# A change to a kernel

A Trainium2 kernel in raw Bass. Each change is traced through the code before it is run; then its result is given, and at the end why.

## The inputs

From the reference program:

~~~python
D_MODEL = 1024
BATCH = 1
SEQ = 256
DEPTH = 2
MEM_LEN = 256
CHUNK = 64
Q_BLOCK = 128
ROPE_THETA = 10000.0
EPS = 1e-6
NEG_BIG = -1e30
DIFF_HEADS = 8
DIFF_HD = 64
DIFF_VD = 2 * DIFF_HD
DIFF_W = DIFF_HEADS * DIFF_VD
LRU_W = D_MODEL
LRU_BLOCKS = 8
LRU_BW = LRU_W // LRU_BLOCKS
CONV_W = 4
RG_C = 8.0
XATTN_HEADS = 4
XATTN_HD = D_MODEL // XATTN_HEADS
XATTN_W = XATTN_HEADS * XATTN_HD
N_BRANCH = 3
D_FF = 4 * D_MODEL
IN_SPLITS = (
    2 * DIFF_HEADS * DIFF_HD,
    2 * DIFF_HEADS * DIFF_HD,
    DIFF_W,
    LRU_W,
    LRU_W,
    XATTN_W,
    N_BRANCH * D_MODEL,
)
N_IN = sum(IN_SPLITS)
DEPTH_2 = 1
HEAD_DIM = 64
N_SB = 4
N_MOBA = 4
N_FOX = 4
N_DSA = 4
BRANCH_W = 4 * HEAD_DIM
N_BRANCH_2 = 4
MOBA_BLOCK = 256
MOBA_TOPK = 3
MOBA_Q_CHUNK = 32
DSA_TOPK = 256
IDX_HEADS = 8
IDX_DIM = 32
T5_BUCKETS = 32
T5_MAX_DIST = 128
D_FF_2 = 2816
CONV_W_2 = 3
RMS_EPS = 1e-6
NEG_BIG_2 = -1e30
P_IN = int(sum(IN_SIZES))
_drawn_inputs = setup_inputs
def setup_inputs(seed=0):
    out = dict(first_inputs(seed))
    for name, value in second_inputs(seed + 1).items():
        if name != "x":
            out[name + "_2"] = value
    return out
def setup_inputs(seed=0):
    import zlib
    import numpy as np
    out = dict(_drawn_inputs(seed))
    spreads = {}
    factors = {'norm_mem': 5.793,
     'rg_ba': 5.621,
     'rg_bi': 2.695,
     'norm_mix_g_2': 6.228,
     'norm_ffn_g_2': 7.435,
     'norm_final_g_2': 8.051,
     'fox_b_f_2': 8.0,
     'conv_b_2': 28.933}
    for name, (base, spread) in spreads.items():
        noise = np.random.default_rng([zlib.crc32(name.encode()), seed]).standard_normal(out[name].shape)
        drawn = base * np.exp(spread * noise) if base else spread * noise
        out[name] = __import__('jax').numpy.asarray(drawn.astype(out[name].dtype))
    for name, factor in factors.items():
        out[name] = (out[name] * factor).astype(out[name].dtype)
    return out
~~~

## The kernel

This version passes the check below. Parts that the changes do not touch are left out, as marked.

~~~python
import math
from contextlib import ExitStack
import numpy as np
import concourse.bass as bass
from concourse import mybir
from concourse.alu_op_type import AluOpType as ALU
ACT = mybir.ActivationFunctionType
AX = mybir.AxisListType
F32 = mybir.dt.float32
F32R = mybir.dt.float32r
BF16 = mybir.dt.bfloat16
P = 128
D = 1024
S = 256
DEPTH = 2
KC = D // P
TB = S // P
EPS = 1e-6
NEG = -1e30
TILE = 2048
RAW, HI, LO = 4, 4, 2
A_HEADS, A_HD = 8, 64
X_HEADS, X_HD = 4, 256
A_FF = 4 * D
A_UP = A_FF // 256
B_FF = 2816
B_UP = B_FF // 256
# ... lines 28 to 33 left out
T_GM, T_PM, T_GA, T_PA, T_GL, T_PL, T_OUT = 32, 36, 40, 44, 48, 52, 56
T_UP = 60
A_TILES = T_UP + 2 * A_UP
# ... lines 37 to 39 left out
T2_OUT = T2_GATE + 4 * 5
T2_FFN = T2_OUT + 4
B_TILES = T2_FFN + 3 * B_UP
N_TILES = DEPTH * A_TILES + B_TILES
# ... lines 44 to 50 stand in the diff
def _columns(*sizes):
# ... lines 52 to 56 left out
PA, _na = _columns(("mix_pre", 8), ("mlp_pre", 8), ("mem", 8), ("b_gate", 24), ("conv_w", 32), ("conv_b", 8),
                   ("rg_ba", 8), ("rg_bi", 8), ("rg_lambda", 8), ("subln", 1), ("one_minus_init", 1), ("init", 1),
# ... lines 59 to 65 stand in the diff
    t5_rows = nc.dram_tensor("t5_rows", (8, 512), F32, kind="Internal").ap()
    t5_skewed = nc.dram_tensor("t5_skewed", (8, P, SKEW + 1), F32, kind="Internal").ap()
    with ExitStack() as ctx:
        def sb(name, shape, dt=F32):
            return ctx.enter_context(nc.sbuf_tensor(name, shape, dt))
        def sem(name):
            return ctx.enter_context(nc.semaphore(name))
        w_raw = sb("w_raw", [P, RAW, TILE])
        w_hi = sb("w_hi", [P, HI, TILE], F32R)
        w_lo = sb("w_lo", [P, LO, TILE], F32R)
# ... lines 76 to 81 stand in the diff
        op_lo = [sb("opA_lo", [P, KC, S], F32R), sb("opB_lo", [P, KC, S], F32R)]
        B = [sb(f"B{n}", [P, 2080 if n == 0 else 2048]) for n in range(7)]
        merged = sb("merged", [P, 2048])
        gate = sb("gate", [P, 2048])
# ... lines 86 to 90 left out
        ident = sb("ident", [P, P])
# ... lines 92 to 94 left out
        diag = sb("diag", [P, TB, P])
        eps = sb("eps", [P, 1])
        psum = ctx.enter_context(nc.psum_tensor("psum", [P, 8, 512], F32))
        def tok(buf):
            return buf[:, 0:2048].rearrange("p (b f) -> p b f", b=TB)
        def feat(buf):
            return buf[:, 0:2048].rearrange("p (c t) -> p c t", c=KC)
        k_mem, v_mem, q_t, k_t, v_a, q_mem, o_a = feat(B[0]), tok(B[1]), feat(B[2]), feat(B[3]), tok(B[4]), feat(B[5]), tok(B[6])
# ... lines 103 to 106 left out
        y_tok = tok(B[1])
        gains = tok(B[4])
# ... lines 109 to 111 left out
        def sm(a, n=1):
            return small[:, a:a + n]
        SS, VAR, SD, RS, NMAX, ZSUM, RZ, R2 = 0, 16, 32, 48, 64, 68, 72, 76
# ... lines 115 to 120 left out
        norm_ss, sub_ss, norm_sd, norm_x = (sem(n) for n in ("norm_ss", "sub_ss", "norm_sd", "norm_x"))
        turned = sem("turned")
        op_hi_done = sem("op_hi_done")
        op_ready = sem("op_ready")
        act_evac, dve_evac = sem("act_evac"), sem("dve_evac")
# ... lines 126 to 134 left out
        masks_ready = sem("masks_ready")
        out_ss, post_ss, post_var, post_sd, post_gained = (sem(n) for n in ("out_ss", "post_ss", "post_var", "post_sd", "post_gained"))
        x_ready = sem("x_ready")
# ... lines 138 to 140 left out
        relu_done, up_used, ffn_ready, ffn_used = sem("relu_done"), sem("up_used"), sem("ffn_ready"), sem("ffn_used")
        dve_step, act_step, rs_ready = sem("dve_step"), sem("act_step"), sem("rs_ready")
# ... lines 143 to 148 stand in the diff
        v_b = tok(B[3])
        V_COL, W_COL, F_COL = (0, 256, 512, 768), 832, 840
# ... lines 151 to 161 left out
        (t5_loaded, t5_rows_ready, t5_evac, t5_stored, t5_skewed_in, bias_in, b_masks_in, final_in) = (sem(n) for n in (
            "t5_loaded", "t5_rows_ready", "t5_evac", "t5_stored", "t5_skewed_in", "bias_in", "b_masks_in", "final_in"))
        b_ss, b_sd, b_x, b_turned, b_hi, b_ready = (sem("b_" + n) for n in (
            "ss", "sd", "x", "turned", "hi", "ready"))
        b_bank = sem("b_bank")
        gate_open = sem("gate_open")
        x_part, xb_ss, xb_sum, y_done = sem("x_part"), sem("xb_ss"), sem("xb_sum"), sem("y_done")
# ... lines 169 to 176 left out
        out_part, x_b = sem("out_part"), sem("x_b")
# ... lines 178 to 225 left out
        def _(pe):
# ... lines 227 to 249 left out
            def col_tok(t, s, bank, op, piece=None):
                parts = (op_hi[op], op_lo[op])
                def product(w, a, ks, first, last):
                    w = w.rearrange("p (k n) -> p k n", k=KC)
                    for b in range(TB):
                        for k in ks:
                            ins = nc.tensor.matmul(psum[:, bank, b * 256:(b + 1) * 256], parts[a][:, k, b * P:(b + 1) * P],
                                                   w[:, k, :], start=(first and b == 0 and k == 0),
# ... lines 258 to 264 stand in the diff
                    for b in range(TB):
                        for n in range(2):
# ... lines 267 to 290 stand in the diff
                T = l * A_TILES
                def ready(op, g=3):
                    pe.wait_ge(op_ready, l * (4 * N_OPS) + (4 * op + g + 1))
                def tile(t, product, op, piece=None):
                    if t >= 4:
                        if t - 4 in ACT_EVAC:
                            pe.wait_ge(act_evac, l * N_ACT_EVAC + ACT_EVAC[t - 4])
                        else:
                            pe.wait_ge(dve_evac, l * N_DVE_EVAC + DVE_EVAC[t - 4])
# ... lines 300 to 308 stand in the diff
                for t in range(T_XQ, T_QK):
# ... lines 310 to 402 left out
                for n in range(2):
                    tile(T_GA + n, col_feat, 1)
# ... lines 405 to 413 stand in the diff
                    tile(t, col_feat, 0)
                for t in range(T_GL, T_PL):
                    tile(t, col_feat, 1)
# ... lines 417 to 443 stand in the diff
                pe.wait_ge(hi_ready, t + 1)
                pe.wait_ge(lo_ready, t + 1)
                for n in range(4):
                    for i, (w, a) in enumerate(((w_hi[:, s % HI, :], 0), (w_hi[:, s % HI, :], 1), (w_lo[:, s % LO, :], 0))):
                        w = w.rearrange("p (k n) -> p k n", k=2)
                        for c in (2 * n, 2 * n + 1):
                            for k in range(2):
                                ins = nc.tensor.matmul(psum[:, n, (c % 2) * S:(c % 2 + 1) * S], w[:, k, c * P:(c + 1) * P],
                                                       parts[a][:, k, :], start=(i == 0 and c % 2 == 0 and k == 0),
                                                       stop=(i == 2 and k == 1), skip_group_check=True)
# ... lines 454 to 461 stand in the diff
                (col_feat if t < N_FEAT else col_tok)(T0 + t, t, t % 4, 0, b_piece(B_MIX) if t == 0 else None)
# ... lines 463 to 573 left out
            branch_product(3)
# ... lines 575 to 583 stand in the diff
                    if j >= 2:
                        pe.wait_ge(f_evac, 2 * (j - 2) + n + 1)
                    col_feat(T0 + t + n, t + n, 2 * (j % 2) + n, 0, b_piece(B_FFN) if j == n == 0 else None)
# ... lines 587 to 593 stand in the diff
                f_down(j - 1)
            f_down(B_UP - 1)
        @block.scalar
        def _(act):
            act.dma_start(ident[:], ident_in).then_inc(ident_loaded, 16)
# ... lines 599 to 601 left out
# ... lines 602 to 607 stand in the diff
                for c in range(KC):
                    if c % 2 == 0:
# ... lines 610 to 624 stand in the diff
# ... lines 625 to 627 left out
            with act.Fori(0, DEPTH) as l:
                T = l * A_TILES
# ... lines 630 to 634 left out
                def empty_gate(t, func, branch, n):
                    act.wait_ge(tile_done, T + t + 1)
                    for c in range(2):
                        col = PA["b_gate"] + branch * KC + 2 * n + c
# ... lines 639 to 641 left out
                def turns(norm):
# ... lines 643 to 651 stand in the diff
# ... lines 652 to 751 left out
                nc.scalar.activation(op_hi[0][:].rearrange("p c t -> p (c t)"), B[6][:], ACT.Identity).then_inc(op_hi_done, 1)
# ... lines 753 to 755 left out
                for n in range(4):
# ... lines 757 to 775 stand in the diff
                act.dma_start(B[6][:], mem_normed).then_inc(mem_loaded, 16)
                def relu(j, t, slot, first=False):
                    act.wait_ge(tile_done, T + (t + 1))
# ... lines 779 to 788 left out
# ... lines 789 to 811 stand in the diff
# ... lines 812 to 864 left out
            def branch_hi(b):
                act.wait_ge(b_out, 4 * (b + 1))
                if b:
                    act.wait_ge(tile_done, T0 + T2_GATE + 5 * b)
                nc.scalar.activation(op_hi[1][:, 0:2, :], psum[:, 7, :].rearrange("p (a t) -> p a t", a=2), ACT.Identity).then_inc(b_hi, 1)
            sb_softplus_tail(0)
            for h in range(4):
                if h < 3:
                    empty_gate_b(0, h + 1)
# ... lines 874 to 885 stand in the diff
# ... lines 886 to 912 left out
# ... lines 913 to 927 stand in the diff
                t = T2_FFN + (0 if j == 0 else 2 + 3 * (j - 1))
                for n in range(2):
                    act.wait_ge(tile_done, T0 + t + n + 1)
# ... lines 931 to 935 left out
                if j >= 2:
# ... lines 937 to 944 stand in the diff
        def _(dve):
            step = Steps(dve, dve_step, DVE_STEPS)
            def split(t, s, round_of_slot):
                dve.wait_ge(raw_loaded[s], round_of_slot * 16 + 16)
                nc.vector.tensor_copy(w_hi[:, s, :], w_raw[:, s, :]).then_inc(hi_ready, 1)
            nc.vector.memset(eps[:], EPS).then_inc(masks_ready, 1)
            nc.vector.memset(rowmask[:], 0.0).then_inc(masks_ready, 1)
# ... lines 952 to 962 stand in the diff
                        hi_part(2)
                    ins = nc.vector.scalar_tensor_tensor(
                        op_lo[which][:, c, :], psum[:, 4 + c // 2, (c % 2) * S:(c % 2 + 1) * S], gain(c),
# ... lines 966 to 977 stand in the diff
# ... lines 978 to 986 left out
            with dve.Fori(0, DEPTH) as l:
# ... lines 988 to 990 left out
                def hi_part(n=1):
                    his[0] += n
                    dve.wait_ge(op_hi_done, l * 41 + (KC + his[0]))
                def after(t, evac=None):
                    dve.wait_ge(tile_done, T + t + 1)
# ... lines 996 to 1003 stand in the diff
                step(nc.vector.tensor_tensor(prep[:, 32:160], par[:, PA["lambda_q"]:PA["lambda_q"] + 128],
                                             par[:, PA["lambda_k"]:PA["lambda_k"] + 128], ALU.mult))
                nc.vector.tensor_reduce(prep[:, 8:10], prep[:, 32:160].rearrange("p (a n) -> p a n", a=2), AX.X,
                                        ALU.add).then_inc(par_d, 1)
# ... lines 1008 to 1127 left out
                dve.wait_ge(d_kept, l * A_HEADS + A_HEADS)
# ... lines 1129 to 1135 stand in the diff
                after(T_GA)
# ... lines 1137 to 1162 left out
                for n in range(4):
# ... lines 1164 to 1169 left out
                    nc.vector.tensor_tensor(op_lo[1][:, 2 * n:2 * n + 2, :], feat(merged)[:, 2 * n:2 * n + 2, :],
                                            op_hi[1][:, 2 * n:2 * n + 2, :].bitcast(F32), ALU.subtract).then_inc(op_ready, 1)
                after(T_PL + 3)
# ... lines 1173 to 1201 stand in the diff
                    if i is None:
                        dve.wait_ge(tile_done, T + (t + 1))
# ... lines 1204 to 1230 left out
                for c in range(KC):
                    hi_part()
                    ins = nc.vector.scalar_tensor_tensor(
                        op_lo[0][:, c, :], feat(B[6])[:, c, :], par[:, PA["mem"] + c:PA["mem"] + c + 1],
# ... lines 1235 to 1248 stand in the diff
            bstep = Steps(dve, b_step, 0)
# ... lines 1250 to 1253 left out
            def after_b(t, evac=None):
                dve.wait_ge(tile_done, T0 + t + 1)
                if evac:
                    evac()
# ... lines 1258 to 1265 stand in the diff
            dve.wait_ge(b_evac_a, N_FEAT + N_TOK)
# ... lines 1267 to 1313 left out
            def mix_branch(b, part_done=None):
                dve.wait_ge(gate_open, b + 1)
                for n in range(5):
                    if n < 4:
                        if n < 3:
                            dve.wait_ge(b_bank, 3 * b + n + 1)
                        else:
                            dve.wait_ge(tile_done, T0 + T2_GATE + 5 * (b + 1))
                        cols = slice(n * 512, (n + 1) * 512)
                        dst = gate if b else merged
                        ins = nc.vector.tensor_tensor(dst[:, cols], psum[:, n, :], gate[:, cols], ALU.mult).then_inc(b_evac_d, 1)
                    if n and b:
                        dve.wait_ge(b_evac_d, 4 * b + n)
                        cols = slice((n - 1) * 512, n * 512)
                        ins = nc.vector.tensor_tensor(merged[:, cols], merged[:, cols], gate[:, cols], ALU.add)
                        if b == 3:
                            ins.then_inc(out_part, 1)
                    if part_done and n >= 2:
                        part_done(n - 2)
                if b == 3:
                    part_done(3)
                    return
                if b == 0:
                    dve.wait_ge(b_evac_d, 4)
                    nc.vector.sem_inc(b_mixed, 1)
                else:
                    ins.then_inc(b_mixed, 1)
                    dve.wait_ge(b_mixed, b + 1)
# ... lines 1342 to 1349 left out
            def s_softmax(b, h):
                g = 4 * (b - 1) + h
                dve.wait_ge(s_scores, g + 1)
                e = 2 * (h % 2)
                if b == 1 and h == 0:
                    dve.wait_ge(bias_in, 16 * 16)
                for u in range(TB):
                    n = (u + 1) * P
                    sc, dst = psum[:, 4 + h % 2, u * 256:u * 256 + n], expd[:, e + u, 0:n]
                    if b == 2:
                        ins = nc.vector.scalar_tensor_tensor(dst, sc, c_col[:, 4 * u + h:4 * u + h + 1], minus_c_row[:, h, 0:n], ALU.add, ALU.add)
                    else:
                        ins = nc.vector.tensor_tensor(dst, sc, bias_b[h + (4 if b == 3 else 0)][:, u, 0:n], ALU.add)
                bstep(ins)
                if b == 2:
                    for u in range(TB):
                        own = expd[:, e + u, u * P:(u + 1) * P]
                        ins = nc.vector.tensor_tensor(own, own, causal, ALU.add)
                    bstep(ins)
                for u in range(TB):
                    ins = nc.vector.tensor_reduce(sm(NMAX + e + u), expd[:, e + u, 0:(u + 1) * P], AX.X, ALU.max, negate=True)
                ins.then_inc(s_max, 1)
                dve.wait_ge(s_exp, g + 1)
                bstep(nc.vector.reciprocal(sm(RZ + e, 2), sm(ZSUM + e, 2)))
                for u in range(TB):
                    p = expd[:, e + u, 0:(u + 1) * P]
                    ins = nc.vector.tensor_scalar(p, p, sm(RZ + e + u), None, ALU.mult)
                ins.then_inc(s_probs, 1)
            def keep_taken(h):
                for u in range(TB):
                    n = (u + 1) * P
                    ins = nc.vector.scalar_tensor_tensor(bias_b[4 + h][:, u, 0:n], index[:, u, 0:n], -NEG, bias_b[4 + h][:, u, 0:n],
# ... lines 1382 to 1389 stand in the diff
                    if b == 1:
# ... lines 1391 to 1407 left out
            def add_out(n):
                def evac():
                    dst = x[:, :, n * 256:(n + 1) * 256]
                    nc.vector.tensor_tensor(dst, dst, psum[:, n, :].rearrange("p (b n) -> p b n", b=TB), ALU.add).then_inc(x_part, 1)
# ... lines 1412 to 1423 stand in the diff
            def f_convolve(j):
# ... lines 1425 to 1453 left out
            for j in range(B_UP):
# ... lines 1455 to 1457 left out
                f_convolve(j)
# ... lines 1459 to 1472 stand in the diff
    n = w.shape[1] // 256
# ... lines 1474 to 1509 left out
    both = [f(ang).astype(np.float32).reshape(TB, P, half).transpose(1, 0, 2) for f in (np.cos, np.sin)]
# ... lines 1511 to 1564 left out
    rows = np.zeros((33, 512), np.float32)
    rows[bucket, np.arange(512)] = 1.0
    rows[32] = np.where(n < 0, NEG, 0.0)
# ... lines 1568 to 1572 left out
    def tok(v):
        return np.ascontiguousarray(v.reshape(TB, P, -1).transpose(1, 0, 2))
# ... lines 1575 to 1590 left out
~~~

## The check

Each version is built for the chip and then run in the instruction-level simulator with its race detector on. The run must end, and the outputs must be finite and agree with the reference within bounds. A version can fail by a data race, a semaphore race, a deadlock, NaN or inf, wrong values, a read of memory that it has not written, or a refusal by the build. The simulator fills memory that was never written with NaN and refuses most reads of bytes that still belong to an earlier tile.

## Change 1, to the kernel above

~~~diff
--- before.py
+++ after.py
@@ -44,7 +44,7 @@
 SKEW = 3 * P
 assert A_TILES % RAW == 0 and N_TILES % 2 == 0
 _ACT_TILES = [t for t in range(T_UP) if not (T_QK <= t < T_AV or T_PM <= t < T_GA or T_PA <= t < T_GL or T_PL <= t)]
-_DVE_TILES = [t for t in range(T_UP) if t not in _ACT_TILES]
+_DVE_TILES = [t for t in range(T_UP - 1) if t not in _ACT_TILES]
 ACT_EVAC = {t: n + 1 for n, t in enumerate(_ACT_TILES)}
 DVE_EVAC = {t: n + 1 for n, t in enumerate(_DVE_TILES)}
 N_ACT_EVAC, N_DVE_EVAC = len(_ACT_TILES), len(_DVE_TILES)
@@ -59,7 +59,7 @@
                    ("lambda_q", 128), ("lambda_k", 128))
 PB, _nb = _columns(("mix", 8), ("ffn", 8), ("fox_b", 4), ("conv_w", 3 * 4 * B_UP), ("conv_b", 4 * B_UP))
 N_PAR = max(_na, _nb)
-DVE_STEPS, ACT_STEPS = 49, 1
+DVE_STEPS, ACT_STEPS = 53, 1
 def build(nc, stream, x_in, mem_in, params, post_gain, rg_w, cos_in, sin_in, ident_in, masks_in, t5_in,
           final_gain, out):
     mem_normed = nc.dram_tensor("mem_normed", (P, KC * S), F32, kind="Internal").ap()
@@ -76,6 +76,7 @@
         raw_loaded = [sem(f"raw_loaded{s}") for s in range(RAW)]
         hi_ready = sem("hi_ready")
         lo_ready = sem("lo_ready")
+        half_done = sem("half_done")
         tile_done = sem("tile_done")
         x = sb("x", [P, TB, D])
         op_hi = [sb("opA_hi", [P, KC, S], F32R), sb("opB_hi", [P, KC, S], F32R)]
@@ -143,6 +144,7 @@
         MEM_OP, MIX_OP, X_OP, SUB_OP, LRU_OP, OUT_OP, MLP_OP, N_OPS = 0, 1, 2, 3, 4, 5, 6, 7
         B_MIX, B_BRANCH, B_OUT, B_FFN = 0, 4, 8, 12
         MIX, SUB, MLP, N_NORMS = 1, 2, 3, 3
+        NORM_AT, NORM_COUNT = {MIX: 2, SUB: 4, MLP: 5}, 5
         f_b = [feat(B[0])[:, c, :] for c in range(8)] + [feat(B[1])[:, c, :] for c in range(8)] \
             + [B[2][:, c * S:(c + 1) * S] for c in range(2)]
         SB_Q, SB_K, MB_Q, MB_K, FX_Q, FX_K, DS_Q, DS_K, IX_K, IX_Q = 0, 2, 4, 6, 8, 10, 12, 14, 15, 16
@@ -258,7 +260,7 @@
                                                    stop=(last and k == KC - 1), skip_group_check=True)
                     return ins
                 passes(t, s, product, piece)
-            def row_tok(t, s, slot, first_tile, last_tile):
+            def row_tok(t, s, slot, first_tile):
                 parts = (op_hi[1], op_lo[1])
                 def product(w, a, ks, first, last):
                     w = w.rearrange("p (k n) -> p k n", k=2)
@@ -267,24 +269,42 @@
                             for k in range(2):
                                 ins = nc.tensor.matmul(psum[:, 4 + 2 * b + n, :], parts[a][:, 2 * slot + k, b * P:(b + 1) * P],
                                                        w[:, k, n * 512:(n + 1) * 512], start=(first_tile and first and k == 0),
-                                                       stop=(last_tile and last and k == 1), skip_group_check=True)
+                                                       stop=False, skip_group_check=True)
                     return ins
                 passes(t, s, product)
-            def turn(src, signal, diagonal=True):
-                for c in range(KC):
-                    for b in range(TB):
-                        dst = psum[:, 4 + c // 2, (c % 2) * S + b * P:(c % 2) * S + (b + 1) * P]
-                        rows = src[:, b, c * P:(c + 1) * P]
-                        if diagonal:
-                            ins = nc.tensor.matmul(dst, rows, diag[:, b, :], start=True, stop=True)
-                        else:
-                            ins = nc.tensor.transpose(dst, rows, ident[:])
-                    if c % 2:
-                        ins.then_inc(signal, 1)
+            def turn(src, signal, half_ready):
+                for b in range(TB):
+                    pe.wait_ge(norm_x if signal is turned else b_x, half_ready + b)
+                    for c in range(KC):
+                        ins = nc.tensor.matmul(psum[:, 4 + c // 2, (c % 2) * S + b * P:(c % 2) * S + (b + 1) * P],
+                                               src[:, b, c * P:(c + 1) * P], diag[:, b, :], start=True, stop=True)
+                        if b and c % 2:
+                            ins.then_inc(signal, 1)
+            def out_tile(t, s, op):
+                pe.wait_ge(hi_ready, t + 1)
+                pe.wait_ge(lo_ready, t + 1)
+                for b in range(TB):
+                    for i, (w, part) in enumerate(((w_hi[:, s % HI, :], op_hi), (w_hi[:, s % HI, :], op_lo), (w_lo[:, s % LO, :], op_hi))):
+                        w = w.rearrange("p (k n) -> p k n", k=KC)
+                        for k in range(KC):
+                            ins = nc.tensor.matmul(psum[:, 3 + b, 0:256], part[op][:, k, b * P:(b + 1) * P], w[:, k, :],
+                                                   start=(i == 0 and k == 0), stop=(i == 2 and k == KC - 1))
+                    ins.then_inc(tile_done if b else half_done, 1)
+            def row_tok_end(t, s, slot):
+                pe.wait_ge(hi_ready, t + 1)
+                pe.wait_ge(lo_ready, t + 1)
+                for b in range(TB):
+                    for w, part in ((w_hi[:, s % HI, :], op_hi), (w_hi[:, s % HI, :], op_lo), (w_lo[:, s % LO, :], op_hi)):
+                        w = w.rearrange("p (k n) -> p k n", k=2)
+                        for n in range(2):
+                            for k in range(2):
+                                ins = nc.tensor.matmul(psum[:, 4 + 2 * b + n, :], part[1][:, 2 * slot + k, b * P:(b + 1) * P],
+                                                       w[:, k, n * 512:(n + 1) * 512], start=False, stop=(k == 1),
+                                                       skip_group_check=True)
+                    ins.then_inc(tile_done if b else half_done, 1)
             pe.wait_ge(t5_loaded, 16)
             nc.tensor.matmul(psum[0:8, 0, :], B[1][0:33, 512:520], B[1][0:33, 0:512], start=True, stop=True).then_inc(t5_rows_ready, 1)
-            pe.wait_ge(norm_x, 1)
-            turn(tok(B[6]), turned)
+            turn(tok(B[6]), turned, 1)
             pe.wait_ge(t5_evac, 1)
             pe.wait_ge(masks_ready, 4)
             with pe.Fori(0, DEPTH) as l:
@@ -300,9 +320,8 @@
                     product(T + t, t, t % 4, op, piece)
                 for t in range(T_K, T_V):
                     tile(t, col_feat, 0, (lambda g: ready(MEM_OP, g)) if t == T_K else None)
-                pe.wait_ge(norm_x, l * N_NORMS + 1 + MIX)
                 pe.wait_ge(mem_copied, 1)
-                turn(x, turned)
+                turn(x, turned, l * NORM_COUNT + (NORM_AT[MIX] + 1))
                 for t in range(T_V, T_XQ):
                     tile(t, col_tok, 0)
                 ready(MIX_OP)
@@ -405,9 +424,14 @@
                     for c in range(4):
                         rg(4 * n + c)
                 tile(T_GA + 2, col_feat, 1)
-                pe.wait_ge(norm_x, l * N_NORMS + 1 + SUB)
+                pe.wait_ge(norm_x, l * NORM_COUNT + (NORM_AT[SUB] + 1))
                 pe.wait_ge(rg_evac, l * KC + KC)
-                turn(tok(B[6]), turned, diagonal=False)
+                for c in range(KC):
+                    for b in range(TB):
+                        ins = nc.tensor.transpose(psum[:, 4 + c // 2, (c % 2) * S + b * P:(c % 2) * S + (b + 1) * P],
+                                                  o_a[:, b, c * P:(c + 1) * P], ident[:])
+                    if c % 2:
+                        ins.then_inc(turned, 1)
                 tile(T_GA + 3, col_feat, 1)
                 ready(SUB_OP)
                 for t in range(T_PA, T_GL):
@@ -417,27 +441,29 @@
                 ready(LRU_OP)
                 for t in range(T_PL, T_OUT):
                     tile(t, col_feat, 0)
-                for t in range(T_OUT, T_UP):
+                for t in range(T_OUT, T_UP - 1):
                     tile(t, col_tok, 1, (lambda g: ready(OUT_OP, g)) if t == T_OUT else None)
-                pe.wait_ge(norm_x, l * N_NORMS + 1 + MLP)
-                turn(x, turned)
+                pe.wait_ge(dve_evac, l * N_DVE_EVAC + DVE_EVAC[T_UP - 5])
+                out_tile(T + (T_UP - 1), T_UP - 1, 1)
+                turn(x, turned, l * NORM_COUNT + (NORM_AT[MLP] + 1))
                 def up(j, t, s, slot, first=False):
                     if not first:
                         pe.wait_ge(relu_done, l * A_UP + j - 1)
                     col_feat(T + t, s, slot, 0, (lambda g: ready(MLP_OP, g)) if first == "operand" else None)
-                def down(j, t, s, slot, first, last):
+                def down(j, t, s, slot, first=False):
                     pe.wait_ge(ffn_ready, l * A_UP + j + 1)
-                    row_tok(T + t, s, slot, first, last)
+                    row_tok(T + t, s, slot, first)
                 up(0, T_UP, T_UP, 0, "operand")
                 up(1, T_UP + 1, T_UP + 1, 1, True)
-                down(0, T_UP + 2, T_UP + 2, 0, True, False)
+                down(0, T_UP + 2, T_UP + 2, 0, True)
                 with pe.Fori(0, A_UP // 2 - 1) as i:
                     t0 = T_UP + 3
                     up(i * 2 + 2, i * 4 + t0, t0, 0)
-                    down(i * 2 + 1, i * 4 + t0 + 1, t0 + 1, 1, False, False)
+                    down(i * 2 + 1, i * 4 + t0 + 1, t0 + 1, 1)
                     up(i * 2 + 3, i * 4 + t0 + 2, t0 + 2, 1)
-                    down(i * 2 + 2, i * 4 + t0 + 3, t0 + 3, 0, False, False)
-                down(A_UP - 1, A_TILES - 1, A_TILES - 1, 1, False, True)
+                    down(i * 2 + 2, i * 4 + t0 + 3, t0 + 3, 0)
+                pe.wait_ge(ffn_ready, l * A_UP + A_UP)
+                row_tok_end(T + (A_TILES - 1), A_TILES - 1, 1)
             T0 = DEPTH * A_TILES
             def row_feat(t, s):
                 parts = (op_hi[1], op_lo[1])
@@ -454,8 +480,7 @@
                     ins.then_inc(tile_done if n == 3 else b_bank, 1)
             def b_piece(op):
                 return lambda g: pe.wait_ge(b_ready, op + g + 1)
-            pe.wait_ge(b_x, 1)
-            turn(x, b_turned)
+            turn(x, b_turned, 1)
             for t in range(N_FEAT + N_TOK):
                 if t >= 4:
                     pe.wait_ge(b_evac_a, t - 3)
@@ -575,9 +600,11 @@
             for n in range(4):
                 pe.wait_ge(b_evac_d, 12 + n + 1)
                 t = T2_OUT + n
-                col_tok(T0 + t, t, n, 0, b_piece(B_OUT) if n == 0 else None)
-            pe.wait_ge(b_x, 2)
-            turn(x, b_turned)
+                if n < 3:
+                    col_tok(T0 + t, t, n, 0, b_piece(B_OUT) if n == 0 else None)
+                else:
+                    out_tile(T0 + t, t, 0)
+            turn(x, b_turned, 3)
             def f_up(j):
                 t = T2_FFN + (0 if j == 0 else 2 + 3 * (j - 1))
                 for n in range(2):
@@ -587,7 +614,10 @@
             def f_down(j):
                 t = T2_FFN + 3 * (j + 1) + 1 if j < B_UP - 1 else B_TILES - 1
                 pe.wait_ge(f_ready, j + 1)
-                row_tok(T0 + t, t, j % 2, j == 0, j == B_UP - 1)
+                if j < B_UP - 1:
+                    row_tok(T0 + t, t, j % 2, j == 0)
+                else:
+                    row_tok_end(T0 + t, t, j % 2)
             f_up(0)
             for j in range(1, B_UP):
                 f_up(j)
@@ -602,6 +632,10 @@
             step = Steps(act, act_step, ACT_STEPS)
             def squares(b, src, col, signal):
                 nc.scalar.activation(tok(gate)[:, b, :], src, ACT.Square, accum_out=sm(SS + col + b)).then_inc(signal, 1)
+            def norm_root(b, src, col, ss, sd):
+                squares(b, src, col, ss[0])
+                act.wait_ge(*ss)
+                root(sm(SD + col + b), sm(SS + col + b), D, sd)
             def root(dst, src, n, signal):
                 nc.scalar.activation(dst, src, ACT.Sqrt, scale=1.0 / n, bias=eps[:]).then_inc(signal, 1)
             def operand_hi(which, turns, signal, ready, gain):
@@ -610,15 +644,13 @@
                         act.wait_ge(signal, turns + c // 2 + 1)
                     nc.scalar.activation(op_hi[which][:, c, :], psum[:, 4 + c // 2, (c % 2) * S:(c % 2 + 1) * S],
                                          ACT.Identity, scale=gain(c)).then_inc(ready, 1)
+            act.wait_ge(masks_ready, 1)
             for b in range(TB):
                 act.wait_ge(mem_half_in[b], 16)
-                squares(b, tok(B[6])[:, b, :], 0, norm_ss)
+                norm_root(b, tok(B[6])[:, b, :], 0, (norm_ss, b + 1), norm_sd)
             act.dma_start(x[:], x_in).then_inc(x_loaded, 16)
             act.dma_start(cos[:], cos_in).then_inc(rope_in, 16)
             act.dma_start(sin[:], sin_in).then_inc(rope_in, 16)
-            act.wait_ge(norm_ss, TB)
-            act.wait_ge(masks_ready, 1)
-            root(sm(SD, 2), sm(SS, 2), D, norm_sd)
             act.wait_ge(par_in, 16)
             operand_hi(0, 0, turned, op_hi_done, lambda c: par[:, PA["mem"] + c:PA["mem"] + c + 1])
             act.wait_ge(op_ready, 4)
@@ -643,9 +675,7 @@
                     return l * (4 * N_NORMS) + 4 * norm
                 for b in range(TB):
                     act.wait_ge(x_ready, l * 4 + b + 1)
-                    squares(b, x[:, b, :], 2, norm_ss)
-                act.wait_ge(norm_ss, l * 4 + 4)
-                root(sm(SD + 2, 2), sm(SS + 2, 2), D, norm_sd)
+                    norm_root(b, x[:, b, :], 2, (norm_ss, l * 4 + (b + 3)), norm_sd)
                 act.wait_ge(par_d, l + 1)
                 step(nc.scalar.activation(prep[:, 0:8], prep[:, 0:8], ACT.Exp))
                 nc.scalar.activation(prep[:, 16:18], prep[:, 8:10], ACT.Exp).then_inc(par_a, 1)
@@ -757,19 +787,24 @@
                     act.wait_ge(merged_part, l * 4 + n + 1)
                     nc.scalar.activation(op_hi[1][:, 2 * n:2 * n + 2, :], feat(merged)[:, 2 * n:2 * n + 2, :],
                                          ACT.Identity).then_inc(op_hi_done, 1)
-                for n in range(4):
+                for n in range(3):
                     act.wait_ge(tile_done, T + (T_OUT + n + 1))
                     for b in range(TB):
                         ins = nc.scalar.activation(B[5][:, (2 * n + b) * 256:(2 * n + b + 1) * 256], psum[:, n, b * 256:(b + 1) * 256],
                                                    ACT.Square, accum_out=sm(SS + 8 + 4 * b + n))
                     ins.then_inc(out_ss, 1)
-                act.wait_ge(post_var, l + 1)
-                root(sm(SD + 4, 2), sm(VAR, 2), D, post_sd)
+                for b in range(TB):
+                    if b == 0:
+                        act.wait_ge(half_done, l * 2 + 1)
+                    else:
+                        act.wait_ge(tile_done, T + T_UP)
+                    nc.scalar.activation(B[5][:, (6 + b) * 256:(7 + b) * 256], psum[:, 3 + b, 0:256],
+                                         ACT.Square, accum_out=sm(SS + 11 + 4 * b)).then_inc(out_ss, 1)
+                    act.wait_ge(post_var, l * 2 + b + 1)
+                    root(sm(SD + 4 + b), sm(VAR + b), D, post_sd)
                 for b in range(TB):
                     act.wait_ge(x_ready, l * 4 + (b + 3))
-                    squares(b, x[:, b, :], 6, norm_ss)
-                act.wait_ge(norm_ss, l * 4 + 6)
-                root(sm(SD + 6, 2), sm(SS + 6, 2), D, norm_sd)
+                    norm_root(b, x[:, b, :], 6, (norm_ss, l * 4 + (b + 5)), norm_sd)
                 operand_hi(0, turns(MLP), turned, op_hi_done, lambda c: par[:, PA["mlp_pre"] + c:PA["mlp_pre"] + c + 1])
                 act.wait_ge(op_ready, l * (4 * N_OPS) + 4 * (MLP_OP + 1))
                 act.dma_start(par[:], params[l + 1]).then_inc(par_in, 16)
@@ -789,23 +824,21 @@
                 for c in range(KC):
                     nc.scalar.activation(op_hi[0][:, c, :], feat(B[6])[:, c, :], ACT.Identity,
                                          scale=par[:, PA["mem"] + c:PA["mem"] + c + 1]).then_inc(op_hi_done, 1)
-                act.wait_ge(tile_done, T + A_TILES)
-                squares(0, psum[:, 4:6, :].rearrange("p a n -> p (a n)"), 4, post_ss)
-                act.wait_ge(post_gained, l * 2 + 1)
-                squares(1, psum[:, 6:8, :].rearrange("p a n -> p (a n)"), 4, post_ss)
-                act.wait_ge(post_ss, l * 2 + 2)
-                root(sm(SD + 8, 2), sm(SS + 4, 2), D, post_sd)
+                for b in range(TB):
+                    if b == 0:
+                        act.wait_ge(half_done, l * 2 + 2)
+                    else:
+                        act.wait_ge(tile_done, T + A_TILES)
+                    squares(b, psum[:, 4 + 2 * b:6 + 2 * b, :].rearrange("p a n -> p (a n)"), 8, post_ss)
+                    act.wait_ge(post_ss, l * 2 + b + 1)
+                    root(sm(SD + 8 + b), sm(SS + 8 + b), D, post_sd)
                 assert step.n == ACT_STEPS, step.n
             T0 = DEPTH * A_TILES
             act.wait_ge(par_in, 16 * (DEPTH + 1))
             act.wait_ge(t5_skewed_in, 8 * 16)
-            def norm_root_b(n, x_done, col):
-                for b in range(TB):
-                    act.wait_ge(*x_done(b))
-                    squares(b, x[:, b, :], col, b_ss)
-                act.wait_ge(b_ss, 2 * n)
-                root(sm(SD + col, 2), sm(SS + col, 2), D, b_sd)
-            norm_root_b(1, lambda b: (x_ready, 4 * DEPTH + b + 1), 0)
+            for b in range(TB):
+                act.wait_ge(x_ready, 4 * DEPTH + b + 1)
+                norm_root(b, x[:, b, :], 0, (b_ss, b + 1), b_sd)
             operand_hi(0, 0, b_turned, b_hi, lambda c: par[:, PB["mix"] + c:PB["mix"] + c + 1])
             act.preload_act_table_set("natural_log_exp_and_others")
             act.wait_ge(op_ready, DEPTH * 4 * N_OPS + 4)
@@ -874,12 +907,12 @@
                 sb_weights(h)
                 if h < 3:
                     sb_softplus_tail(h + 1)
+            branch_hi(0)
             act.wait_ge(c_sums, 1)
             for a in range(2):
                 ins = nc.scalar.activation(minus_c_row[:, 2 * a:2 * a + 2, :].rearrange("p h n -> p (h n)"), psum[:, 4 + 2 * a, :],
                                            ACT.Identity, scale=-1.0)
             ins.then_inc(c_kept, 1)
-            branch_hi(0)
             act.wait_ge(c_sums, 2)
             nc.scalar.activation(c_col, psum[:, 5, 0:8], ACT.Identity).then_inc(c_kept, 1)
             open_gate_b(0)
@@ -913,15 +946,19 @@
             for n in range(4):
                 act.wait_ge(out_part, n + 1)
                 nc.scalar.activation(op_hi[0][:, 2 * n:2 * n + 2, :], feat(merged)[:, 2 * n:2 * n + 2, :], ACT.Identity).then_inc(b_hi, 1)
-            for n in range(4):
+            for n in range(3):
                 act.wait_ge(x_part, n + 1)
                 for b in range(TB):
                     ins = nc.scalar.activation(gate[:, (2 * n + b) * 256:(2 * n + b + 1) * 256], x[:, b, n * 256:(n + 1) * 256],
                                                ACT.Square, accum_out=sm(SS + 8 + 4 * b + n))
                 ins.then_inc(xb_ss, 1)
             act.dma_start(merged[:, 0:D], final_gain).then_inc(final_in, 16)
-            act.wait_ge(xb_sum, 1)
-            root(sm(SD + 2, 2), sm(VAR, 2), D, b_sd)
+            for b in range(TB):
+                act.wait_ge(x_part, 4 + b)
+                nc.scalar.activation(gate[:, (6 + b) * 256:(7 + b) * 256], x[:, b, 768:1024],
+                                     ACT.Square, accum_out=sm(SS + 11 + 4 * b)).then_inc(xb_ss, 1)
+                act.wait_ge(xb_sum, b + 1)
+                root(sm(SD + 2 + b), sm(VAR + b), D, b_sd)
             operand_hi(0, 4, b_turned, b_hi, lambda c: par[:, PB["ffn"] + c:PB["ffn"] + c + 1])
             act.wait_ge(pads_zero, 1)
             for j in range(B_UP):
@@ -937,8 +974,9 @@
                     act.wait_ge(f_gated, j - 1)
                 nc.scalar.activation(gelu_g[:, j % 2, :], conved[:, j % 2, 0:2, :].rearrange("p a t -> p (a t)"), ACT.Gelu).then_inc(f_gelu, 1)
             act.preload_act_table_set("sqrt_and_others")
-            norm_root_b(2, lambda b: (x_b, b + 1), 4)
             for b in range(TB):
+                act.wait_ge(x_b, b + 1)
+                norm_root(b, x[:, b, :], 4, (b_ss, b + 3), b_sd)
                 act.wait_ge(y_done, b + 1)
                 act.dma_start(out[:, b, :], y_tok[:, b, :]).then_inc(out_done, 16)
         @block.vector
@@ -952,11 +990,10 @@
             nc.vector.memset(colmask[:], NEG).then_inc(masks_ready, 1)
             dve.wait_ge(masks_ready, 3)
             nc.vector.memset(rowmask[:, 0:64], 1.0).then_inc(masks_ready, 1)
-            def diagonal(sd, rs, own, signal):
-                own(nc.vector.reciprocal(rs, sd))
-                for b in range(TB):
-                    ins = nc.vector.tensor_scalar(diag[:, b, :], ident[:], rs[:, b:b + 1], None, ALU.mult)
-                ins.then_inc(signal, 1)
+            def diagonal(b, col, sd, own, signal):
+                dve.wait_ge(*sd)
+                own(nc.vector.reciprocal(sm(RS + col + b), sm(SD + col + b)))
+                nc.vector.tensor_scalar(diag[:, b, :], ident[:], sm(RS + col + b), None, ALU.mult).then_inc(signal, 1)
             def operand_lo(which, hi_part, ready, gain):
                 for c in range(KC):
                     if c % 2 == 0:
@@ -966,12 +1003,12 @@
                         op_hi[which][:, c, :].bitcast(F32), ALU.mult, ALU.subtract)
                     if c % 2:
                         ins.then_inc(ready, 1)
-            def own_first(ins):
-                ins.then_inc(rs_ready, 1)
-                dve.wait_ge(rs_ready, 1)
             dve.wait_ge(ident_loaded, 16)
-            dve.wait_ge(norm_sd, 1)
-            diagonal(sm(SD, 2), sm(RS, 2), own_first, norm_x)
+            for b in range(TB):
+                def own(ins):
+                    ins.then_inc(rs_ready, 1)
+                    dve.wait_ge(rs_ready, b + 1)
+                diagonal(b, 0, (norm_sd, b + 1), own, norm_x)
             dve.wait_ge(t5_rows_ready, 1)
             nc.vector.tensor_copy(B[1][0:8, 1024:1536], psum[0:8, 0, :]).then_inc(t5_evac, 1)
             split(0, 0, 0)
@@ -996,8 +1033,8 @@
                     if evac:
                         evac()
                     split(T + t + 4, (t + 4) % 4, l * (A_TILES // 4) + (t + 4) // 4)
-                dve.wait_ge(norm_sd, l * N_NORMS + (1 + MIX))
-                diagonal(sm(SD + 2, 2), sm(RS + 2, 2), step, norm_x)
+                for b in range(TB):
+                    diagonal(b, 2, (norm_sd, l * NORM_COUNT + (NORM_AT[MIX] + b + 1)), step, norm_x)
                 lam = par[:, PA["rg_lambda"]:PA["rg_lambda"] + 8]
                 nc.vector.scalar_tensor_tensor(prep[:, 0:8], lam, -1.0, lam, ALU.mult, ALU.min)
                 nc.vector.tensor_scalar(prep[:, 24:32], lam, 0.0, -1.0, ALU.min, ALU.mult)
@@ -1129,7 +1166,7 @@
                 step(nc.vector.tensor_tensor(B[4][:], B[6][:], B[6][:], ALU.mult))
                 ins = nc.vector.tensor_reduce(prep[:, 32:48], B[4][:].rearrange("p (a n) -> p a n", n=P), AX.X, ALU.add)
                 ins.then_inc(sub_ss, 1)
-                dve.wait_ge(norm_sd, l * N_NORMS + (1 + SUB))
+                dve.wait_ge(norm_sd, l * NORM_COUNT + (NORM_AT[SUB] + 1))
                 step(nc.vector.reciprocal(prep[:, 48:64], prep[:, 48:64]))
                 heads = B[6][:].rearrange("p (a n) -> p a n", n=P)
                 nc.vector.tensor_tensor(heads, heads, prep[:, 48:64].unsqueeze(2).to_broadcast([P, 16, P]), ALU.mult).then_inc(norm_x, 1)
@@ -1173,29 +1210,30 @@
                 def gained(n):
                     def evac():
                         cols = slice(n * 256, (n + 1) * 256)
-                        dve.wait_ge(out_ss, l * 4 + n + 1)
+                        dve.wait_ge(out_ss, l * 5 + n + 1)
                         if n == 0:
                             dve.wait_ge(gain_in, l * 16 + 16)
-                        if n == 3:
-                            nc.vector.tensor_reduce(sm(VAR, 2), sm(SS + 8, 8).rearrange("p (b n) -> p b n", b=TB), AX.X,
-                                                    ALU.add).then_inc(post_var, 1)
                         nc.vector.tensor_tensor(y_tok[:, :, cols], psum[:, n, :].rearrange("p (b n) -> p b n", b=TB),
                                                 gains[:, 0:1, cols].to_broadcast([P, TB, 256]), ALU.mult).then_inc(dve_evac, 1)
                     return evac
-                def add_normed(k):
-                    col = 4 + 4 * k
-                    dve.wait_ge(post_sd, l * 2 + k + 1)
-                    step(nc.vector.reciprocal(sm(RS + col, 2), sm(SD + col, 2)))
-                    for b in range(TB):
-                        nc.vector.scalar_tensor_tensor(x[:, b, :], y_tok[:, b, :], sm(RS + col + b), x[:, b, :],
-                                                       ALU.mult, ALU.add).then_inc(x_ready, 1)
+                def add_normed(k, b):
+                    col = 4 + 4 * k + b
+                    dve.wait_ge(post_sd, l * 4 + (2 * k + b + 1))
+                    step(nc.vector.reciprocal(sm(RS + col), sm(SD + col)))
+                    dve.wait_ge(post_gained, l * 4 + (2 * k + b + 1))
+                    nc.vector.scalar_tensor_tensor(x[:, b, :], y_tok[:, b, :], sm(RS + col), x[:, b, :],
+                                                   ALU.mult, ALU.add).then_inc(x_ready, 1)
                 for n in range(3):
                     after(T_OUT + n, gained(n))
-                gained(3)()
                 dve.wait_ge(dve_evac, l * N_DVE_EVAC + N_DVE_EVAC)
-                add_normed(0)
-                dve.wait_ge(norm_sd, l * N_NORMS + (1 + MLP))
-                diagonal(sm(SD + 6, 2), sm(RS + 6, 2), step, norm_x)
+                for b in range(TB):
+                    dve.wait_ge(out_ss, l * 5 + (4 + b))
+                    nc.vector.tensor_reduce(sm(VAR + b), sm(SS + 8 + 4 * b, 4), AX.X, ALU.add).then_inc(post_var, 1)
+                    nc.vector.tensor_tensor(y_tok[:, b, 768:1024], psum[:, 3 + b, 0:256], gains[:, 0, 768:1024],
+                                            ALU.mult).then_inc(post_gained, 1)
+                    add_normed(0, b)
+                for b in range(TB):
+                    diagonal(b, 6, (norm_sd, l * NORM_COUNT + (NORM_AT[MLP] + b + 1)), step, norm_x)
                 after(T_OUT + 3)
                 operand_lo(0, hi_part, op_ready, lambda c: par[:, PA["mlp_pre"] + c:PA["mlp_pre"] + c + 1])
                 def after_mlp(t, i=None):
@@ -1235,14 +1273,11 @@
                         op_hi[0][:, c, :].bitcast(F32), ALU.mult, ALU.subtract)
                     if c % 2:
                         ins.then_inc(op_ready, 1)
-                dve.wait_ge(tile_done, T + A_TILES)
-                for b in (1, 0):
-                    if b == 0:
-                        dve.wait_ge(post_ss, l * 2 + 1)
+                for b in range(TB):
+                    dve.wait_ge(post_ss, l * 2 + b + 1)
                     nc.vector.tensor_tensor(y_tok[:, b, :], psum[:, 4 + 2 * b:6 + 2 * b, :].rearrange("p a n -> p (a n)"),
                                             gains[:, 1, :], ALU.mult).then_inc(post_gained, 1)
-                dve.wait_ge(post_gained, l * 2 + 2)
-                add_normed(1)
+                    add_normed(1, b)
                 after_mlp(A_TILES - 1)
                 assert step.n == DVE_STEPS, step.n
             T0 = DEPTH * A_TILES
@@ -1258,8 +1293,8 @@
                 if T0 + t + 4 < N_TILES:
                     split(T0 + t + 4, (t + 4) % 4, (T0 + t + 4) // 4)
             dve.wait_ge(op_ready, DEPTH * 4 * N_OPS + 4)
-            dve.wait_ge(b_sd, 1)
-            diagonal(sm(SD, 2), sm(RS, 2), bstep, b_x)
+            for b in range(TB):
+                diagonal(b, 0, (b_sd, b + 1), bstep, b_x)
             operand_lo(0, hi_b, b_ready, lambda c: par[:, PB["mix"] + c:PB["mix"] + c + 1])
             for t in range(N_FEAT + N_TOK):
                 after_b(t)
@@ -1382,8 +1417,12 @@
                                                          ALU.mult, ALU.add)
                 return ins
             for b in range(1, 4):
-                s_softmax(b, 0)
-                mix_branch(b - 1)
+                if b == 1:
+                    mix_branch(0)
+                    s_softmax(1, 0)
+                else:
+                    s_softmax(b, 0)
+                    mix_branch(b - 1)
                 after_b(T2_GATE + 5 * b - 1)
                 for h in range(4):
                     after_b(T2_GATE + 5 * b + h)
@@ -1412,12 +1451,16 @@
                 return evac
             for n in range(3):
                 after_b(T2_OUT + n, add_out(n))
-            dve.wait_ge(tile_done, T0 + T2_OUT + 4)
-            add_out(3)()
-            dve.wait_ge(xb_ss, 4)
-            nc.vector.tensor_reduce(sm(VAR, 2), sm(SS + 8, 8).rearrange("p (b n) -> p b n", b=TB), AX.X, ALU.add).then_inc(xb_sum, 1)
-            dve.wait_ge(b_sd, 2)
-            diagonal(sm(SD + 2, 2), sm(RS + 2, 2), bstep, b_x)
+            for b in range(TB):
+                if b == 0:
+                    dve.wait_ge(half_done, 2 * DEPTH + 1)
+                else:
+                    dve.wait_ge(tile_done, T0 + T2_OUT + 4)
+                dst = x[:, b, 768:1024]
+                nc.vector.tensor_tensor(dst, dst, psum[:, 3 + b, 0:256], ALU.add).then_inc(x_part, 1)
+                dve.wait_ge(xb_ss, 4 + b)
+                nc.vector.tensor_reduce(sm(VAR + b), sm(SS + 8 + 4 * b, 4), AX.X, ALU.add).then_inc(xb_sum, 1)
+                diagonal(b, 2, (b_sd, 3 + b), bstep, b_x)
             nc.vector.memset(padded[:, :, :, 0:2], 0.0).then_inc(pads_zero, 1)
             after_b(T2_OUT + 3)
             operand_lo(0, hi_b, b_ready, lambda c: par[:, PB["ffn"] + c:PB["ffn"] + c + 1])
@@ -1459,14 +1502,16 @@
                 if j:
                     after_b(t + 2)
                 f_operand(j)
-            after_b(B_TILES - 1)
+            dve.wait_ge(final_in, 16)
             for b in range(TB):
+                if b == 0:
+                    dve.wait_ge(half_done, 2 * DEPTH + 2)
+                else:
+                    dve.wait_ge(tile_done, T0 + B_TILES)
                 nc.vector.tensor_tensor(x[:, b, :], x[:, b, :], psum[:, 4 + 2 * b:6 + 2 * b, :].rearrange("p a n -> p (a n)"),
                                         ALU.add).then_inc(x_b, 1)
-            dve.wait_ge(final_in, 16)
-            dve.wait_ge(b_sd, 3)
-            bstep(nc.vector.reciprocal(sm(RS + 4, 2), sm(SD + 4, 2)))
-            for b in range(TB):
+                dve.wait_ge(b_sd, 5 + b)
+                bstep(nc.vector.reciprocal(sm(RS + 4 + b), sm(SD + 4 + b)))
                 nc.vector.scalar_tensor_tensor(y_tok[:, b, :], x[:, b, :], sm(RS + 4 + b), merged[:, 0:D], ALU.mult,
                                                ALU.mult).then_inc(y_done, 1)
 def _col_tiles(w):
~~~

### Trace

1. The hunks, in order.
- `_DVE_TILES` loses tile 59. `DVE_STEPS` goes 49→53. `half_done` is new. `NORM_AT`/`NORM_COUNT` replace the count of 3 per layer.
- `row_tok` loses `last_tile`. `turn` goes half by half (b outer) and waits on `norm_x`/`b_x` itself. New `out_tile` writes banks 3 and 4; new `row_tok_end` finishes banks 4,5 then 6,7.
- PE: waits renumbered, SUB transposes inlined, tile 59 and the last down tile use the new helpers. In the second model, `T2_OUT + 3` uses `out_tile` and `turn(x, b_turned, 3)` follows.
- ACT: `norm_root` per half; `out_ss`, `post_var`, `post_sd`, `post_ss`, `xb_ss`, `b_sd` counted per half; `branch_hi(0)` moves before `c_sums`.
- DVE: `diagonal` and `add_normed` per half; `mix_branch(0)` moves before `s_softmax(1, 0)`; the second model's output and final loops are per half.

2. Do the norm counts agree? `norm_x` gets 2 at the start, then MIX 2, SUB 1, MLP 2 per layer. For l=0, MIX gives 3 and 4, SUB 5, MLP 6 and 7; for l=1, MIX gives 8 and 9. PE waits `l * NORM_COUNT + (NORM_AT[MIX] + 1)` = 3 and 4, then 5, then 6 and 7; at l=1 it starts at 8. `norm_ss` waits are 1,2, then 3,4, then 5,6, then 7,8 against four per layer. These counts agree.

3. Does the step assertion hold? Steps gained: MIX diagonal one, MLP diagonal one, `add_normed(0, b)` one, `add_normed(1, b)` one. 49+4 = 53.

4. Is dropping tile 59 from `DVE_EVAC` consistent? `gained(n)` now runs for n=0..2 and increments `dve_evac`; the fourth quarter increments `post_gained`. `N_DVE_EVAC` falls by one and so do the increments. `DVE_EVAC[T_UP - 5]` is tile 55, a T_PL tile in bank 55%4 = 3, so `out_tile` does not overwrite an unread bank 3.

5. Per-half counters in the layers. `out_ss` gets 3+2 = 5, waited as `l * 5 + (4 + b)`. `post_gained` gets 2+2, waited as `l * 4 + (2 * k + b + 1)`. `post_sd` likewise gets four, and `post_var` two. `half_done` gets one from `out_tile` and one from `row_tok_end`: `l * 2 + 1`, `l * 2 + 2`, then 2*DEPTH+1 and +2. `x_ready` still gets four per layer.

6. Statistic cells. `SS + 11 + 4 * b` is 11 or 15, inside the 8..15 group that `sm(SS + 8 + 4 * b, 4)` reduces. The last norm of a layer now uses SS+8 and SS+9, rewritten after `post_var` has shown the earlier reduction done. `VAR + b` is 16 and 17. No cell overlaps a live one.

7. Bank 4 in the layers: `out_tile` half b=1 writes `psum[:, 3 + b, 0:256]`, that is bank 4 columns 0..255, and `turn` next writes banks 4..7. Can `turn` overwrite that half before it is read? ACT reads it under `tile_done` and increments `out_ss`; DVE waits for that `out_ss`, reads bank 4 into `y_tok`, and runs `add_normed(0, 1)`. Only then does a second loop, `for b in range(TB): diagonal(b, 6, ...)`, raise `norm_x` to 6. PE's first MLP half waits on 6, and each diagonal also stands behind `add_normed(0, 1)`, which waits `post_gained` for both halves. So the layers have both reads finished before the overwrite.

8. `row_tok_end`: banks 4,5 finish and raise `half_done`; ACT squares banks 4,5 while PE writes 6,7. DVE reads a half after `post_ss` for it, hence after ACT. The next layer's turn stands behind MIX `norm_x`, which follows both `add_normed(1, b)`. The banks are disjoint, so the Trainium skill's PSUM page rule about two engines in one bank is met.

9. Second model, same pattern. PE: `out_tile(T0 + t, t, 0)` for n=3 writes bank 3 (raising `half_done` to 5, with DEPTH 2), then bank 4 columns 0..255 (raising `tile_done`), then `turn(x, b_turned, 3)`, whose first wait is `pe.wait_ge(b_x, 3)`. Its first matmul, b=0 c=0, writes `psum[:, 4, 0:128]` with `start=True`.

10. What raises `b_x` to 3? The first two come from the opening norm. DVE here has one loop: at b=0 it waits `half_done` 5, adds `psum[:, 3, 0:256]`, waits `xb_ss` 4, reduces, then `diagonal(b, 2, (b_sd, 3 + b), bstep, b_x)` increments `b_x` to 3. At b=1 it waits `tile_done` `T0 + T2_OUT + 4` and only then reads `psum[:, 4, 0:256]` in `nc.vector.tensor_tensor(dst, dst, psum[:, 3 + b, 0:256], ALU.add)`.

11. Is PE held between `b_x` = 3 and its write of bank 4? PE's own `out_tile` is behind it on its queue, so its only gate is `b_x` 3, raised before DVE's b=1 read. The b=1 wait on `b_x` 4 comes after all eight b=0 matmuls. `operand_hi` and `turned` counts gate readers, not this write. Nothing makes the overwrite wait for the DVE read: PE writes bank 4 columns 0..127 while DVE reads columns 0..255. ACT's reads do not help; it squares `x[:, b, 768:1024]`, not the bank. The layers' two-loop form is missing here.

12. What follows from it? DVE's b=1 add and PE's b=0 turn start from the same DVE diagonal. If PE wins, x tokens 128..255 get transposed data in columns 768..895; if DVE is mid-read, both engines are in one bank and quadrant, which the Trainium skill's PSUM page calls a collision. Either way the pair is unordered.

13. Remaining counters: `x_part` 3+2, waited 4 and 5; `xb_ss` 4 and 5; `b_sd` 1,2 then 3,4 then 5,6; `b_ss` 1,2 then 3,4. These match. In the final loop, bank pairs 4,5 and 6,7 are each read after their own signal.

14. The swap of `mix_branch(0)` with `s_softmax(1, 0)` and of `branch_hi(0)` with the `c_sums` wait: the PE order of those products is left out, so whether it can stall is not decided here. ACT's printed `open_gate_b(0)` stands directly after the `c_kept` increments, ahead of any softmax 1 exponent, so no printed line closes a cycle.

15. Forecast: the layer counters hold. The one fault found is the unordered overwrite of bank 4 by the second model's second `turn`, present on every schedule because no wait orders it. The race detector is expected to report it before any output comparison; a stall in the unseen part of step 14 is the lesser possibility.

Verdict before the run: it fails with a data race (chance of passing: 6 in 100).

### Result

The version failed with a data race.

~~~text
PsumBankConflict: PSUM bank conflict (core 0): DVE READ(psum) and the earlier PE WRITE(psum) both use PSUM bank 4, partitions 0-31, and nothing orders them: the earlier instruction is PE instruction #10534 and engine DVE is only synchronized with PE instructions through #10532.
Prior Instruction I-6418 :  PE Matmult out=[dt.float32@psum_set+2304:[[4096, 128], [1, 128]]] in=[dt.float32@diag_set:[[256, 128], [1, 128]], dt.float32@x_set+128:[[2048, 128], [1, 128]]] start_tensor_calc=True stop_tensor_calc=True tile_size=(128, 128) tile_position=(0, 0) 
Current Instruction I-10645 : DVE TensorTensor wait:S[tile_done]>=221 out=[dt.float32@x_set+1792:[[2048, 128], [1, 256]]] in=[dt.float32@x_set+1792:[[2048, 128], [1, 256]], dt.float32@psum_set+2048:[[4096, 128], [1, 256]]] op=AluOpType.add  update:S[x_part]++1
~~~

## Trying a fix

Step 11 found this fault. PE instruction #10534 is the `turn` write at `psum_set+2304`, bank 4; the DVE add under `tile_done` 221 reads `psum_set+2048` and is synchronized only through #10532. Both diagonals must follow both adds, as in the layers.

~~~diff
--- before.py
+++ after.py
@@ -1461,4 +1461,5 @@
                 dve.wait_ge(xb_ss, 4 + b)
                 nc.vector.tensor_reduce(sm(VAR + b), sm(SS + 8 + 4 * b, 4), AX.X, ALU.add).then_inc(xb_sum, 1)
+            for b in range(TB):
                 diagonal(b, 2, (b_sd, 3 + b), bstep, b_x)
             nc.vector.memset(padded[:, :, :, 0:2], 0.0).then_inc(pads_zero, 1)
~~~

`b_x` 3 now follows the b=1 `xb_ss` wait, which stands behind that half's `x_part` increment and so behind its read of bank 4. Counts are unchanged, and ACT needs only `x_part` and `xb_sum` to reach both roots, so no cycle forms. The final per-half loop comes after the failure point and could hide a second fault, but its banks and counts agree, so passing is likely. Chance of passing: 88 in 100.

The patched version passed the check.

The pass confirms the cause and shows nothing hidden behind it in the simulator; the patched version was not run on a chip. The patch cures the fault. "Both diagonals must follow both adds" is too strict: the b=1 diagonal already did, and the b=0 one needs only the b=1 bank read before it, yet now also waits for `xb_ss` 5 and the second reduction. Given up is the overlap of the turn's b=0 matmuls with the b=1 statistics. No other printed place needs mending.

## Why change 1 failed

The deciding rule is the Trainium skill's PSUM rule that two engines must not meet in one bank and quadrant, even at disjoint columns. A chip would be harmed when they overlap: error 1004 and wrong data. An add that reads after the c=0 matmul is wrong even without overlap. Before the change the fourth output tile sat in bank 3, outside the turn's banks, and the one `diagonal` call followed the single add that read it.

The trace in hindsight. The forecast was right, and steps 9 to 11 decided it; they hold. Step 12 speaks of the columns that c=0 writes; the message names the c=1 matmul, in the same bank at columns that the add does not read, which adds to the trace and does not contradict it. Step 14 rested on left-out PE lines. The patched version keeps the `mix_branch(0)` and `branch_hi(0)` moves, so its pass shows that they do not stall in the simulator. The patch also leaves the counts of steps 2 to 8 and 13 as they were, and the run ended with them in place.

To carry over. When a stage is split into halves and its ready signal is raised per half, list the PSUM banks that the first released consumer writes and check that no half still unread lies in the same bank and quadrant as one of those writes, even at other columns.
